# MoE expert loop: gathering the next expert pair's per-slot scales one unit earlier through a staging tile

A Trainium2 kernel in raw Bass, reviewed for correctness before it was run.

## The reference

~~~python
import jax, jax.numpy as jnp
from jax import lax
import numpy as np
D_MODEL = 1024
BATCH = 1
SEQ = 256
DEPTH = 2
DEC_BATCH = 8
DEC_SEQ = 1
PAST_LEN = 2048
PAGE_SIZE = 128
POOL_WIDTH = D_MODEL // 2
POOL_WINDOWS = (2, 4, 8, 16)
POOL_GROUPS = len(POOL_WINDOWS)
POOL_GROUP_DIM = POOL_WIDTH // POOL_GROUPS
POOL_BUF = max(POOL_WINDOWS) - 1
RET_HEADS = 8
RET_HEAD_DIM = 64
RET_WIDTH = RET_HEADS * RET_HEAD_DIM
RET_CHUNK = 128
ROPE_THETA = 10000.0
MIX_WIDTH = POOL_WIDTH + RET_WIDTH
IN_WIDTH = POOL_WIDTH + 4 * RET_WIDTH
D_FF = 2816
N_EXPERTS = 8
TOP_K = 2
D_FF_EXPERT = 1408
N_DENSE = (DEPTH + 1) // 2
N_MOE = DEPTH // 2
PLE_DIM = 256
NORM_EPS = 1e-6
kernel_name = "hymba_pool_retention_moe_step"
def rmsnorm(x, g):
    xf = x.astype(jnp.float32)
    y = xf * lax.rsqrt(jnp.mean(xf * xf, axis=-1, keepdims=True) + NORM_EPS)
    return (y * g.astype(jnp.float32)).astype(x.dtype)
def rope(x, pos):
    half = RET_HEAD_DIM // 2
    inv = ROPE_THETA ** (-jnp.arange(half, dtype=jnp.float32) / half)
    ang = pos.astype(jnp.float32)[:, None] * inv[None, :]
    cos = jnp.cos(ang)[None, :, None, :]
    sin = jnp.sin(ang)[None, :, None, :]
    xf = x.astype(jnp.float32)
    x1, x2 = xf[..., :half], xf[..., half:]
    return jnp.concatenate([x1 * cos - x2 * sin, x1 * sin + x2 * cos], axis=-1)
def pool_mixer(u, buf, pos0, w_pool, scale):
    B, L, _ = u.shape
    xp = jnp.concatenate([buf.astype(u.dtype), u], axis=1)
    c = jnp.cumsum(xp.astype(jnp.float32), axis=1)
    c = jnp.pad(c, ((0, 0), (1, 0), (0, 0)))
    end = c[:, POOL_BUF + 1:POOL_BUF + 1 + L]
    pos = pos0 + jnp.arange(L)
    means = []
    for g, w in enumerate(POOL_WINDOWS):
        sl = slice(g * POOL_GROUP_DIM, (g + 1) * POOL_GROUP_DIM)
        s = end[:, :, sl] - c[:, POOL_BUF + 1 - w:POOL_BUF + 1 - w + L, sl]
        cnt = jnp.minimum(pos + 1, w).astype(jnp.float32)[None, :, None]
        means.append(s / cnt)
    mean = jnp.concatenate(means, axis=-1)
    d = (mean - u.astype(jnp.float32)).reshape(B, L, POOL_GROUPS, POOL_GROUP_DIM)
    y = jnp.einsum('blgc,gcd->blgd', d, w_pool.astype(jnp.float32)).reshape(B, L, POOL_WIDTH)
    y = y * scale.astype(jnp.float32)
    return y, xp[:, -POOL_BUF:]
def retention(q, k, v, S0):
    B, L, H, D = q.shape
    C = RET_CHUNK if L % RET_CHUNK == 0 else L
    n = L // C
    log_g = jnp.log1p(-jnp.power(2.0, -5.0 - jnp.arange(H, dtype=jnp.float32)))
    idx = jnp.arange(C, dtype=jnp.float32)
    rel = idx[:, None] - idx[None, :]
    dmask = jnp.where(rel >= 0, jnp.exp(log_g[:, None, None] * jnp.maximum(rel, 0.0)), 0.0)
    xi = jnp.exp(log_g[None, :] * (idx[:, None] + 1.0))
    zeta = jnp.exp(log_g[None, :] * (C - 1.0 - idx)[:, None])
    g_c = jnp.exp(log_g * C)
    def to_chunks(t):
        return t.reshape(B, n, C, H, D).swapaxes(0, 1)
    def step(S, qkv):
        qc, kc, vc = qkv
        sc = jnp.einsum('bnhd,bmhd->bhnm', qc, kc) * dmask[None]
        inner = jnp.einsum('bhnm,bmhe->bnhe', sc, vc)
        cross = jnp.einsum('bnhd,bhde->bnhe', qc, S) * xi[None, :, :, None]
        S = S * g_c[None, :, None, None] + jnp.einsum('bmhd,bmhe->bhde', kc * zeta[None, :, :, None], vc)
        return S, inner + cross
    S, o = lax.scan(step, S0.astype(jnp.float32), (to_chunks(q), to_chunks(k), to_chunks(v)))
    return o.swapaxes(0, 1).reshape(B, L, H, D), S
def mixer(hn, buf, S, pos0, w_in, w_pool, pool_scale, w_o):
    B, L, _ = hn.shape
    z = jnp.einsum('bld,de->ble', hn, w_in)
    u = z[..., :POOL_WIDTH]
    q, k, v, g = jnp.split(z[..., POOL_WIDTH:], 4, axis=-1)
    pos = pos0 + jnp.arange(L)
    q = rope(q.reshape(B, L, RET_HEADS, RET_HEAD_DIM), pos)
    k = rope(k.reshape(B, L, RET_HEADS, RET_HEAD_DIM), pos) * (RET_HEAD_DIM ** -0.5)
    v = v.reshape(B, L, RET_HEADS, RET_HEAD_DIM).astype(jnp.float32)
    o, S_new = retention(q, k, v, S)
    mu = jnp.mean(o, axis=-1, keepdims=True)
    var = jnp.mean(jnp.square(o - mu), axis=-1, keepdims=True)
    o = ((o - mu) * lax.rsqrt(var + NORM_EPS)).reshape(B, L, RET_WIDTH)
    o = o * jax.nn.silu(g.astype(jnp.float32))
    pool_out, buf_new = pool_mixer(u, buf, pos0, w_pool, pool_scale)
    mix = jnp.concatenate([pool_out, o], axis=-1).astype(hn.dtype)
    return jnp.einsum('ble,ed->bld', mix, w_o), buf_new, S_new.astype(S.dtype)
def swiglu(x, wg, wu, wd):
    h = jax.nn.silu(jnp.einsum('bld,df->blf', x, wg)) * jnp.einsum('bld,df->blf', x, wu)
    return jnp.einsum('blf,fd->bld', h, wd)
def moe(x, w_router, wg, wu, wd):
    logits = jnp.einsum('bld,de->ble', x.astype(jnp.float32), w_router.astype(jnp.float32))
    vals, idx = lax.top_k(logits, TOP_K)
    wts = jax.nn.softmax(vals, axis=-1)
    gates = jnp.sum(jax.nn.one_hot(idx, N_EXPERTS, dtype=jnp.float32) * wts[..., None], axis=-2)
    y = jnp.zeros(x.shape, jnp.float32)
    for e in range(N_EXPERTS):
        y = y + gates[..., e:e + 1] * swiglu(x, wg[e], wu[e], wd[e]).astype(jnp.float32)
    return y.astype(x.dtype)
def layer(i, h, p_l, buf, S, pos0, norm1, w_in, w_pool, pool_scale, w_o, norm2,
          ffn_w_gate, ffn_w_up, ffn_w_down, moe_router, moe_w_gate, moe_w_up, moe_w_down,
          w_ple, w_ple_gate):
    mix, buf_new, S_new = mixer(rmsnorm(h, norm1[i]), buf, S, pos0, w_in[i], w_pool[i], pool_scale[i], w_o[i])
    h = h + mix
    hn = rmsnorm(h, norm2[i])
    j = i // 2
    if i % 2 == 0:
        f = swiglu(hn, ffn_w_gate[j], ffn_w_up[j], ffn_w_down[j])
    else:
        f = moe(hn, moe_router[j], moe_w_gate[j], moe_w_up[j], moe_w_down[j])
    h = h + f
    gate = jax.nn.sigmoid(jnp.einsum('bld,de->ble', h, w_ple_gate[i]).astype(jnp.float32))
    e = jnp.einsum('blp,pd->bld', p_l, w_ple[i]).astype(jnp.float32)
    h = h + (gate * e).astype(h.dtype)
    return h, buf_new, S_new
def setup_inputs(seed: int = 0) -> dict:
    key = jax.random.key(seed)
    ks = jax.random.split(key, 24)
    f32 = jnp.float32
    nrm = lambda k, s, sc: jax.random.normal(k, s, f32) * sc
    return {
        "x_prompt": nrm(ks[0], (BATCH, SEQ, D_MODEL), 1.0),
        "x_sample": nrm(ks[1], (DEC_BATCH, DEC_SEQ, D_MODEL), 1.0),
        "state_pool": nrm(ks[2], (DEPTH, DEC_BATCH, POOL_BUF, POOL_WIDTH), 1.0),
        "state_ret": nrm(ks[3], (DEPTH, DEC_BATCH, RET_HEADS, RET_HEAD_DIM, RET_HEAD_DIM), 0.5),
        "p_prompt": nrm(ks[4], (DEPTH, BATCH, SEQ, PLE_DIM), 1.0),
        "p_sample": nrm(ks[5], (DEPTH, DEC_BATCH, DEC_SEQ, PLE_DIM), 1.0),
        "norm1": 1.0 + nrm(ks[6], (DEPTH, D_MODEL), 0.05),
        "w_in": nrm(ks[7], (DEPTH, D_MODEL, IN_WIDTH), D_MODEL ** -0.5),
        "w_pool": nrm(ks[8], (DEPTH, POOL_GROUPS, POOL_GROUP_DIM, POOL_GROUP_DIM), POOL_GROUP_DIM ** -0.5),
        "pool_scale": 1.0 + nrm(ks[9], (DEPTH, POOL_WIDTH), 0.1),
        "w_o": nrm(ks[10], (DEPTH, MIX_WIDTH, D_MODEL), MIX_WIDTH ** -0.5),
        "norm2": 1.0 + nrm(ks[11], (DEPTH, D_MODEL), 0.05),
        "ffn_w_gate": nrm(ks[12], (N_DENSE, D_MODEL, D_FF), D_MODEL ** -0.5),
        "ffn_w_up": nrm(ks[13], (N_DENSE, D_MODEL, D_FF), D_MODEL ** -0.5),
        "ffn_w_down": nrm(ks[14], (N_DENSE, D_FF, D_MODEL), D_FF ** -0.5),
        "moe_router": nrm(ks[15], (N_MOE, D_MODEL, N_EXPERTS), D_MODEL ** -0.5),
        "moe_w_gate": nrm(ks[16], (N_MOE, N_EXPERTS, D_MODEL, D_FF_EXPERT), D_MODEL ** -0.5),
        "moe_w_up": nrm(ks[17], (N_MOE, N_EXPERTS, D_MODEL, D_FF_EXPERT), D_MODEL ** -0.5),
        "moe_w_down": nrm(ks[18], (N_MOE, N_EXPERTS, D_FF_EXPERT, D_MODEL), D_FF_EXPERT ** -0.5),
        "w_ple": nrm(ks[19], (DEPTH, PLE_DIM, D_MODEL), PLE_DIM ** -0.5),
        "w_ple_gate": nrm(ks[20], (DEPTH, D_MODEL, D_MODEL), D_MODEL ** -0.5),
        "final_norm": 1.0 + nrm(ks[21], (D_MODEL,), 0.05),
    }
def reference(x_prompt, x_sample, state_pool, state_ret, p_prompt, p_sample, norm1, w_in, w_pool,
              pool_scale, w_o, norm2, ffn_w_gate, ffn_w_up, ffn_w_down, moe_router, moe_w_gate,
              moe_w_up, moe_w_down, w_ple, w_ple_gate, final_norm):
    hp, hs = x_prompt, x_sample
    Bp = x_prompt.shape[0]
    pool_p, ret_p, pool_s, ret_s = [], [], [], []
    for i in range(DEPTH):
        buf0 = jnp.zeros((Bp, POOL_BUF, POOL_WIDTH), x_prompt.dtype)
        S0 = jnp.zeros((Bp, RET_HEADS, RET_HEAD_DIM, RET_HEAD_DIM), x_prompt.dtype)
        hp, bp, sp = layer(i, hp, p_prompt[i], buf0, S0, 0, norm1, w_in, w_pool, pool_scale, w_o, norm2,
                           ffn_w_gate, ffn_w_up, ffn_w_down, moe_router, moe_w_gate, moe_w_up, moe_w_down,
                           w_ple, w_ple_gate)
        hs, bs, ss = layer(i, hs, p_sample[i], state_pool[i], state_ret[i], PAST_LEN, norm1, w_in, w_pool,
                           pool_scale, w_o, norm2, ffn_w_gate, ffn_w_up, ffn_w_down, moe_router, moe_w_gate,
                           moe_w_up, moe_w_down, w_ple, w_ple_gate)
        pool_p.append(bp); ret_p.append(sp); pool_s.append(bs); ret_s.append(ss)
    y_prompt = rmsnorm(hp, final_norm)
    y_sample = rmsnorm(hs, final_norm)
    return (y_prompt, y_sample, jnp.stack(pool_p), jnp.stack(ret_p), jnp.stack(pool_s), jnp.stack(ret_s))
_drawn_inputs = setup_inputs
def setup_inputs(seed=0):
    import zlib
    import numpy as np
    out = dict(_drawn_inputs(seed))
    spreads = {}
    factors = {}
    for name, (base, spread) in spreads.items():
        noise = np.random.default_rng([zlib.crc32(name.encode()), seed]).standard_normal(out[name].shape)
        drawn = base * np.exp(spread * noise) if base else spread * noise
        out[name] = __import__('jax').numpy.asarray(drawn.astype(out[name].dtype))
    for name, factor in factors.items():
        out[name] = (out[name] * factor).astype(out[name].dtype)
    return out
~~~

## The kernel before

This version passed the check below.

Parts that the change does not touch are left out, as marked.

~~~python
from contextlib import ExitStack
import numpy as np
import concourse.bass as bass
from concourse import mybir
F32 = mybir.dt.float32
F32R = mybir.dt.float32r
I32 = mybir.dt.int32
ALU = mybir.AluOpType
ACT = mybir.ActivationFunctionType
AX_X = mybir.AxisListType.X
P = 128
D = 1024
DC = D // P
NP = 256
NS = 8
T = NP + NS
DEPTH = 2
POOL_W = 512
PC = POOL_W // P
WINDOWS = (2, 4, 8, 16)
BUF = 15
HEADS, HD = 8, 64
RC = 512 // P
IN_W = POOL_W + 4 * 512
FF = 2816
NE = 8
FE = 1408
PLE = 256
EPS = 1e-6
PAST = 2048
CAP = 128
CH = 128
STEPS = ((0, 512), (512, 512), (1024, 384))
PAD = 16
RAW = 4
SPL = 4
UNIT = 2048
AHEAD = 2
CONST = {}
# ... lines 40 to 46 left out
NCONST = _at
FIRST_CONST = P + 1
# ... lines 49 to 111 left out
Z_ORDER = ((512, "q"), (1024, "k"), (1536, "v"), (0, "u"), (2048, "g"))
W_IN = [("w_in", 0, DC, at + 256 * j, 256) for at, _ in Z_ORDER for j in range(2)]
W_O = [("w_o", 0, DC, 256 * j, 256) for j in range(4)]
PLEU = [("w_ple", 0, 2, 0, D)] + [("w_ple_gate", 0, DC, 256 * j, 256) for j in range(4)]
EC = FE // P
GROUPS = (EC + 1) // 2
# ... lines 118 to 129 left out
PART, PART_CHUNKS, PART_FULL = part_units()
PART_UNITS = len(PART)
STEP_UNITS, STEP_CHUNKS, STEP_FULL = 2 * PART_UNITS, 2 * PART_CHUNKS, 2 * PART_FULL
assert FF == 2 * FE
MOE_FIRST, MOE_EACH, MOE_TAIL = 16, 18, 2
FF_UNITS = (STEP_UNITS, MOE_FIRST + (NE - 1) * MOE_EACH + MOE_TAIL)
PLE_FULL = DC - 1 + 4
U_MIX, A_MIX, F_MIX = [0], [0], [0]
U_WO, U_FF, U_PLE, A_WO, A_FF, A_PLE, F_FF = [], [], [], [], [], [], []
# ... lines 139 to 149 left out
N_UNITS = U_MIX[DEPTH]
# ... lines 151 to 162 left out
            unit(U_WO[l] + j, [A_WO[l] + 2 * j, A_WO[l] + 2 * j + 1])
        assert count == F_FF[l]
        count += (STEP_FULL, 0)[l]
        unit(U_PLE[l], [A_PLE[l] + m for m in range(DC)])
        for j in range(4):
            unit(U_PLE[l] + 1 + j, [A_PLE[l] + 8 + 2 * j, A_PLE[l] + 9 + 2 * j])
    return table
CHUNK_FULL = chunk_table()
PARTS_AT = {0: 0, 1: 8, 2: 16, 3: 24, 5: 32}
SQUARES_AT = {0: 0, 1: 8, 3: 16, 4: 24, 6: 32}
GAIN = {0: 0, 1: 2, 3: 1}
NORM_STAGE = {(0, "norm1"): 0, (0, "norm2"): 1, (1, "norm1"): 3, (2, "norm1"): 6}
NORM_ORDER = {k: i for i, k in enumerate(NORM_STAGE)}
AFTER = [["norm1"], [], [f"rq{c}" for c in range(RC)], [], [f"rk{c}" for c in range(RC)],
         ["kt0", "kt1", "sc00", "sc01"],
         ["vt0", "vt1", "vs", "o0"], ["sc10", "sc11", "bc0", "bc1", "bc2", "bc3"],
         ["S1", "S2", "win", "tail", "o1"],
         ["qS", "wp0", "wp1", "wp2", "wp3"] + [f"mu{c}" for c in range(RC)],
         ["va"] + [f"rb{c}" for c in range(RC)]]
LAST = (["norm2"], ["tr0", "tr2", "tr4", "lg", "tr1", "lt", "tr3", "tr5", "rt", "pos", "over"])
TOKEN_ORDER = (0, 2, 4, 1, 3, 5)
SIDE = {}
_at = 0
for _l in range(DEPTH):
    for _group in AFTER + [LAST[_l]]:
        for _s in _group:
            SIDE[_l, _s] = _at
            _at += 1
SIDE[DEPTH, "norm1"] = _at
SIDE_MOE = _at
def turn_units(first):
    out = {}
    for s, (lo, n) in enumerate(STEPS):
        for half in range(2):
            out[6 * s + 2 * half] = ("moe_w_gate", 0, 4 * half, 4, lo, n, s)
            out[6 * s + 2 * half + 1] = ("moe_w_up", 0, 4 * half, 4, lo, n, s)
        ps = (s + 2) % 3
        if s or not first:
            a, n = STEPS[ps]
            out[6 * s + 4] = ("moe_w_down", int(s == 0), a // P, 2, 0, D, ps)
            out[6 * s + 5] = ("moe_w_down", int(s == 0), a // P + 2, n // P - 2, 0, D, ps)
    return out
FIRST_TURN, TURN = turn_units(True), turn_units(False)
TAIL_TURN = {4: ("moe_w_down", 0, 8, 2, 0, D, 2), 5: ("moe_w_down", 0, 10, 1, 0, D, 2)}
assert len(FIRST_TURN) == MOE_FIRST and len(TURN) == MOE_EACH and len(TAIL_TURN) == MOE_TAIL
U_MOE, U_EXP1, U_TAIL = U_FF[1], U_FF[1] + MOE_FIRST, U_PLE[1] - MOE_TAIL
def turn_events(kind, odd):
    if kind == "tail":
        return {3: [("t", 2)], 5: [("y", 0)] + [("s", m) for m in range(DC)]}
    ev = {7: [("t", 0)], 12: [("p", 0)], 13: [("t", 1)]}
    if kind != "first":
        ev |= {1: [("t", 2)], 5: [("y", 0)], 8: [("s", 1), ("s", 2)], 9: [("s", 3), ("s", 4)],
               10: [("s", 5), ("s", 6)], 11: [("s", 7)]}
        ev[7] += [("s", 0)]
    if kind == "loop" and odd:
        ev[13] += [("k", 0)]
        ev |= {15: [("g", 0), ("g", 1), ("x", 0), ("x", 1)], 16: [("x", 2), ("x", 3)]}
    return ev
TMP_STEPS = "tspxg"
def tmp_steps(kind, odd):
    return sum(ev[0] in TMP_STEPS for v in turn_events(kind, odd).values() for ev in v)
GATHERS = DC // 2
FIRST_GATHER = 2 + GATHERS
TMP_EXP1 = FIRST_GATHER + tmp_steps("first", False)
TMP_ODD, TMP_EVEN = tmp_steps("loop", True), tmp_steps("loop", False)
TMP_TAIL = TMP_EXP1 + (NE - 2) // 2 * (TMP_ODD + TMP_EVEN) + tmp_steps("last", True)
assert (TMP_ODD + TMP_EVEN) % 2 == 0
U_MOE, U_EXP1, U_TAIL = U_FF[1], U_FF[1] + MOE_FIRST, U_PLE[1] - MOE_TAIL
class Turn:
    def __init__(self, kind, pair=0, half=0):
        self.kind = kind
        self.units = {"first": FIRST_TURN, "tail": TAIL_TURN}.get(kind, TURN)
        if kind == "first":
            self.e = self.e_at = 0
            self.u = self.u_at = U_MOE
            self.k = self.k_at = FIRST_GATHER
        else:
            i = {"loop": half, "last": NE - 2, "tail": NE - 1}[kind]
            self.e_at = 1 + i
            self.u_at = U_EXP1 + MOE_EACH * i
            self.k_at = TMP_TAIL if kind == "tail" else TMP_EXP1 + i // 2 * (TMP_ODD + TMP_EVEN) + i % 2 * TMP_ODD
            self.e = pair * 2 + self.e_at
            self.u = pair * (2 * MOE_EACH) + self.u_at
            self.k = pair * (TMP_ODD + TMP_EVEN) + self.k_at
        self.pair = pair
        self.slot = self.e_at % 2
        self.events = turn_events(kind, self.slot == 1)
        self.at = {pos: n for n, pos in enumerate(sorted(self.units))}
        self.tmp = {}
        for pos in sorted(self.events):
            for ev in self.events[pos]:
                if ev[0] in TMP_STEPS:
                    self.tmp[ev] = len(self.tmp)
    def unit(self, pos):
        return self.u_at + self.at[pos], self.u + self.at[pos]
    def step(self, ev):
        return self.k_at + self.tmp[ev], self.k + self.tmp[ev]
    def gate_bank(self, s):
        return 2 * ((self.e_at + s) % 2)
    def places(self):
        return sorted(set(self.units) | set(self.events))
OVER_PE, OVER_DVE = 1 + EC + DC, 2 + EC + DC
assert 2 * MOE_EACH % RAW == 0 and 2 * MOE_EACH % SPL == 0 and NE % 2 == 0
def program(nc, t):
    with ExitStack() as ctx:
        at = [16512]
        def place(name, shape, dt=F32, offset=None):
            n = 4 * int(np.prod(shape[1:]))
            if offset is None:
                offset = at[0]
                at[0] += (n + 31) // 32 * 32
            return nc.alloc_sbuf_tensor_at(name, list(shape), dt, offset=offset)
        def sem(name):
            return ctx.enter_context(nc.semaphore(name))
# ... lines 277 to 297 left out
        wsum = place("wsum", [P, PC, PAD + T])
        v = place("v", [P, RC, T], F32, wsum_at)
        sg = place("sg", [P, RC, T])
        upad = place("upad", [P, PC, PAD + T])
        sbd = place("sbd", [P, RC, P])
        o = place("o", [P, RC, T])
        S = place("S", [P, NS, RC, HD])
        kv_at = at[0]
        kv = place("kv", [P, 2, 2, RC, HD])
        rt = place("rt", [P, 2, T], F32, kv_at)
        buf = place("buf", [NS * BUF, POOL_W])
        utail = place("utail", [BUF + NS, POOL_W], F32, kv_at)
        s2 = place("s2", [P, RC, HD])
        vs2 = place("vs2", [64, RC, HD])
        qm = place("qm", [P, NS, RC, 2])
        wpool = place("wpool", [P, PC, P])
        pin = place("pin", [P, 2, T])
        mix_at = at[0]
        mh = place("mh", [P, DC, T], F32R)
        ml = place("ml", [P, DC, T], F32R)
        assert at[0] <= 229344, at[0]
        kz = place("kz", [P, 2, 512], F32, mix_at)
        vpad = place("vpad", [P, 2, RC, 3, HD], F32, mix_at + 4096)
        sc = place("sc", [P, 2, RC, CH], F32, mix_at + 4096 + 6144)
        qxi = place("qxi", [P, RC, CH], F32, mix_at + 4096 + 6144 + 4096)
        oc = place("oc", [P, RC, T], F32, x_at)
        osq = place("osq", [P, RC, T], F32, x_at + 4 * RC * T)
        og = place("og", [P, RC, T], F32, x_at + 8 * RC * T)
        rvar = place("rvar", [HEADS, T], F32, x_at + 12 * RC * T)
        fh = place("fh", [P, EC, T], F32R, arena)
        fl = place("fl", [P, EC, T], F32R, arena + 4 * EC * T)
        tg = place("tg", [P, 2, T], F32, mix_at)
        hv = place("hv", [P, 2, T], F32, mix_at + 8 * T)
        esb = place("esb", [P, DC, T], F32, arena)
        sgp = place("sgp", [P, 2, T], F32, arena + 4 * DC * T)
        cur = [arena]
        def moe(name, shape, dt=F32):
            x = place(name, shape, dt, cur[0])
            cur[0] += (4 * int(np.prod(shape[1:])) + 31) // 32 * 32
            return x
        xth = moe("xth", [P, 3, D], F32R)
        xtl = moe("xtl", [P, 3, D], F32R)
        sgate = moe("sgate", [P, 512])
        hid = moe("hid", [P, 512])
        hh = moe("hh", [P, 4, P], F32R)
        hl = moe("hl", [P, 4, P], F32R)
        pick = moe("pick", [P, 3, 2, P], F32R)
        pickT = moe("pickT", [P, T], F32R)
        identr = moe("identr", [P, P], F32R)
        yh = moe("yh", [P, D], F32R)
        yl = moe("yl", [P, D], F32R)
        r = {n: moe("r_" + n, [P, 3, NE]) for n in
             ("lg", "eq", "key", "one", "two", "lg2", "gate", "t2", "sel", "pos", "over")}
        m1, m2, kx, dm, w1, w2 = (moe(n, [P, 3]) for n in ("m1", "m2", "kx", "dm", "w1", "w2"))
        rs = moe("rs", [P, 3])
        rslot = moe("rslot", [P, 2])
        lgs = moe("lgs", [NE, T])
        pose = moe("pose", [P, 3, 2])
        gslot = moe("gslot", [P, 1])
        over1 = moe("over1", [P, 1])
        flag = moe("flag", [1, 1], I32)
        assert cur[0] <= mix_at
        xel = moe("xel", [P, DC, 2, P], F32R)
        assert cur[0] <= mix_at + 8 * DC * T, (cur[0], mix_at)
        owt = place("owt", [P, 2, EC * P], F32, arena)
        ohid = place("ohid", [P, EC, T], F32, arena + 8 * EC * P)
        assert 8 * EC * P + 4 * EC * T <= 8 * 3 * D
        osg = place("osg", [P, T], F32, arena + 8 * 3 * D)
        orow = place("orow", [P, T], F32, arena + 8 * 3 * D + 4 * 512)
        ocol = place("ocol", [P, 3], F32, arena + 8 * 3 * D + 8 * 512)
        hg = place("hg", [P, DC, T], F32, x_at)
        xeh = place("xeh", [P, DC, 2, P], F32R, x_at + 4 * DC * T)
        BLK = ((0, P), (1, P), (2, NS))
        bank = [ctx.enter_context(nc.psum_tensor(f"bank{i}", [P, 512], F32)) for i in range(8)]
        raw_landed = [sem(f"raw_landed{i}") for i in range(RAW)]
        hi_ready, lo_ready, unit_used = sem("hi_ready"), sem("lo_ready"), sem("unit_used")
        x_in, first_in, const_in, layer_in = sem("x_in"), sem("first_in"), sem("const_in"), sem("layer_in")
        pool_kept, state_out, y_out = sem("pool_kept"), sem("state_out"), sem("y_out")
        acc_full, acc_free = sem("acc_full"), sem("acc_free")
        side_full, side_free = sem("side_full"), sem("side_free")
        part_hi, part_lo, sq_ready, ss_added = sem("part_hi"), sem("part_lo"), sem("sq_ready"), sem("ss_added")
        std_ready = sem("std_ready")
        zeroed, cosed, roped, silu_g = sem("zeroed"), sem("cosed"), sem("roped"), sem("silu_g")
        s_decayed, s_ready, qm_ready = sem("s_decayed"), sem("s_ready"), sem("qm_ready")
        qxi_ready, wsummed, d_ready = sem("qxi_ready"), sem("wsummed"), sem("d_ready")
        osq_ready, og_ready, stdv_ready = sem("osq_ready"), sem("og_ready"), sem("stdv_ready")
        s2_ready = sem("s2_ready")
        mix_hi, mix_lo = sem("mix_hi"), sem("mix_lo")
        silu_f, scaled_f, f_hi, f_lo = sem("silu_f"), sem("scaled_f"), sem("f_hi"), sem("f_lo")
        ple_hi, ple_lo, gate_ready, ge_ready = sem("ple_hi"), sem("ple_lo"), sem("gate_ready"), sem("ge_ready")
        identr_ready, moe_zeroed, hg_ready = sem("identr_ready"), sem("moe_zeroed"), sem("hg_ready")
        dm_ready, sig_ready, routed, rowstd = sem("dm_ready"), sem("sig_ready"), sem("routed"), sem("rowstd")
        xt_hi, y_ready = sem("xt_hi"), sem("y_ready")
        tmp_full, tmp_free = sem("tmp_full"), sem("tmp_free")
        sgate_ready, hid_ready, hh_ready = sem("sgate_ready"), sem("hid_ready"), sem("hh_ready")
        pose_ready, pick_ready, xe_hi = sem("pose_ready"), sem("pick_ready"), sem("xe_hi")
        y_hi, y_lo, over_ready = sem("y_hi"), sem("y_lo"), sem("over_ready")
        o_landed = [sem("o_landed0"), sem("o_landed1")]
        o_mean, o_std, o_norm = sem("o_mean"), sem("o_std"), sem("o_norm")
        o_used, o_silu, o_done, o_scaled = sem("o_used"), sem("o_silu"), sem("o_done"), sem("o_scaled")
        dve_step, pool_step = sem("dve_step"), sem("pool_step")
        def C(name, rows=P):
            a, n = CONST[name]
            return const[0:rows, a:a + n]
        ident, rot, mean = C("ident"), C("rot"), C("mean")
        decay = C("decay").rearrange("p (a c n) -> p a c n", a=2, c=RC)
        xi = C("xi").rearrange("p (c n) -> p c n", c=RC)
        wsel = C("wsel", NS * BUF).rearrange("p (g b) -> p g b", g=PC)
        def side_bank(l, name):
            return 4 + (0 if name == "over" else SIDE[l, name] % 4)
        def chunk_full(eng, n):
            by_unit, count = CHUNK_FULL[n]
            eng.wait_ge(unit_used if by_unit else acc_full, count)
        def h_final(eng, stage, m):
            if stage == 0:
                eng.wait_ge(x_in, 48)
            else:
                if stage == 5:
                    eng.wait_ge(tmp_free, TMP_TAIL + 2 + m)
                    return
                first = {1: A_WO[0], 2: A_PLE[0] - DC, 3: A_PLE[0] + DC, 4: A_WO[1],
# ... lines 419 to 511 left out
        def _(pe):
# ... lines 513 to 516 left out
            def chunk(at, n, u, k, w, m, xhi, xlo, row_ready=None):
# ... lines 518 to 520 left out
                H = whi[u % SPL][:, 0:k * w].rearrange("p (k w) -> p k w", k=k)
                L = wlo[u % SPL][:, 0:k * w].rearrange("p (k w) -> p k w", k=k)
# ... lines 523 to 670 left out
            def tmp_bank(off, k):
                if off >= 2:
                    pe.wait_ge(tmp_free, k - 1)
                return bank[6 + off % 2]
            def gather_rstd(a, off, k, count):
# ... lines 676 to 689 left out
            def run_turn(turn):
                e = turn.e
                for pos in turn.places():
                    if pos in turn.units:
# ... lines 694 to 696 left out
                        H = whi[off % SPL][:, 0:n * w].rearrange("p (k w) -> p k w", k=n)
                        L = wlo[off % SPL][:, 0:n * w].rearrange("p (k w) -> p k w", k=n)
                    if pos in turn.units and name != "moe_w_down":
                        if pos == 0:
                            pe.wait_ge(tmp_free, turn.k)
                        if pos % 6 == 0 and not (turn.kind == "first" and s < 2):
                            pe.wait_ge(hid_ready, e * 3 + (s - 1))
                        b = bank[turn.gate_bank(s) + pos % 2][:, 0:w]
                        for kc in range(n):
                            X, Y = xeh[:, k0 + kc, turn.slot, :], xel[:, k0 + kc, turn.slot, :]
# ... lines 707 to 710 left out
                    elif pos in turn.units:
                        if pos % 6 == 4:
                            pe.wait_ge(tmp_free, turn.step(("t", s))[1] + 1)
                            if s == 0 and turn.kind == "first":
                                pe.wait_ge(side_free, SIDE_MOE)
                            if s == 0 and turn.kind != "first":
                                pe.wait_ge(y_lo, e * 2)
                        for i2 in range(n):
                            f = k0 + i2
                            X, Y = hh[:, f - 4 * s, :], hl[:, f - 4 * s, :]
# ... lines 721 to 730 left out
                    for ev in turn.events.get(pos, []):
                        kind, i2 = ev
                        if kind == "t":
                            off, k = turn.step(ev)
                            b = tmp_bank(off, k)
                            pe.wait_ge(hid_ready, e * 3 + (i2 + 1 - 3 * (i2 == 2)))
                            for c in range(STEPS[i2][1] // P):
                                mm = pe.transpose(b[:, c * P:(c + 1) * P], hid[:, c * P:(c + 1) * P], ident)
                            mm.then_inc(tmp_full, 1)
                        elif kind == "s":
                            off, k = turn.step(ev)
                            b = tmp_bank(off, k)
                            if i2 == 0:
# ... lines 744 to 747 left out
                        elif kind == "p":
                            off, k = turn.step(ev)
                            b = tmp_bank(off, k)
                            for j, w in BLK:
# ... lines 752 to 756 left out
                        elif kind == "x":
                            off, k = turn.step(ev)
                            gather(i2, off, k)
                        elif kind == "g":
                            off, k = turn.step(ev)
                            gather_rstd(i2, off, k, turn.pair + 2)
            def over_expert(e):
# ... lines 764 to 782 left out
            for l in range(DEPTH):
# ... lines 784 to 790 left out
                for first_row in (0, PC):
                    for m in range(4):
                        u, n = U_WO[l] + m // 2, A_WO[l] + m
                        H = whi[u % SPL][:, :].rearrange("p (k w) -> p k w", k=DC)
                        L = wlo[u % SPL][:, :].rearrange("p (k w) -> p k w", k=DC)
# ... lines 796 to 817 left out
                else:
# ... lines 819 to 830 left out
                    run_turn(Turn("tail"))
                    pe.wait_ge(hid_ready, 3 * NE)
                    pe.wait_ge(tmp_free, TMP_TAIL + 1 + DC)
                    with pe.If(pe.value_load(flag[0:1, 0:1], min_val=0, max_val=2 * T) > 0):
                        pe.matmul(bank[3][:, 0:T], mean, ssum[:, :], start=True, stop=True).then_inc(o_mean, 1)
# ... lines 836 to 848 left out
        def _(act):
# ... lines 850 to 897 left out
            def wait_step(turn, ev):
                off, k = turn.step(ev)
                act.wait_ge(tmp_full, k + 1)
                return bank[6 + off % 2]
            def run_turn(turn):
                e = turn.e
                for pos in turn.places():
# ... lines 905 to 907 left out
                    if pos % 6 == 3 and pos in turn.units:
# ... lines 909 to 912 left out
                        b = bank[turn.gate_bank(s)]
                        act.activation(sgate[:, 0:n], b[:, 0:n], ACT.Silu, scale=rslot[:, turn.slot:turn.slot + 1]).then_inc(sgate_ready, 1)
                    for ev in turn.events.get(pos, []):
                        kind, i = ev
# ... lines 917 to 1022 left out
        def _(dve):
            steps = 0
            def step(ins):
                nonlocal steps
                steps += 1
# ... lines 1028 to 1075 left out
            def side_step(l, name):
# ... lines 1077 to 1114 left out
                elif name == "S2":
                    dve.wait_ge(side_free, SIDE[l, "S1"] + 1)
                    for hp in range(2):
                        rows = slice(hp * HD, (hp + 1) * HD)
                        decay_c = C("gchunk")[rows, :].unsqueeze(2).to_broadcast([HD, RC, HD])
                        step(dve.tensor_tensor(s2[rows, :, :], sbd[rows, :, rows], decay_c, ALU.mult))
                        last = dve.tensor_tensor(s2[rows, :, :], s2[rows, :, :],
                                                 b[rows, :].rearrange("p (c n) -> p c n", c=RC)[:, :, rows], ALU.add)
# ... lines 1123 to 1175 left out
            def pool_diff(l, g):
                dve.wait_ge(wsummed, PC * l + g + 1)
                dve.wait_ge(side_free, SIDE[l, "win"] + 1)
                early = C("early").rearrange("p (g n) -> p g n", g=PC)[:, g, :]
                step(dve.tensor_tensor(wsum[:, g, PAD:2 * PAD], wsum[:, g, PAD:2 * PAD], early, ALU.mult))
                dve.scalar_tensor_tensor(out=wsum[:, g, PAD:], in0=wsum[:, g, PAD:], scalar=1.0 / WINDOWS[g],
                                         in1=upad[:, g, PAD:], op0=ALU.mult, op1=ALU.subtract).then_inc(d_ready, 1)
# ... lines 1183 to 1196 left out
            def best(src, top, out):
                tie = C("tie").unsqueeze(1).to_broadcast([P, 3, NE])
                step(dve.tensor_reduce(top[:, :], src[:, :, :], AX_X, ALU.max))
                step(dve.tensor_tensor(r["eq"][:, :, :], src[:, :, :], bc(top), ALU.is_equal))
                step(dve.tensor_tensor(r["key"][:, :, :], r["eq"][:, :, :], tie, ALU.mult))
                step(dve.tensor_reduce(kx[:, :], r["key"][:, :, :], AX_X, ALU.max))
                step(dve.tensor_tensor(out[:, :, :], r["key"][:, :, :], bc(kx), ALU.is_equal))
            def route():
                dve.tensor_copy(lgs[:, :], side(1, "lg")[0:NE, 0:T]).then_inc(side_free, 1)
# ... lines 1206 to 1212 left out
                best(r["lg"], m1, r["one"])
                step(dve.scalar_tensor_tensor(out=r["lg2"][:, :, :], in0=r["one"][:, :, :], scalar=-3.0e38,
                                              in1=r["lg"][:, :, :], op0=ALU.mult, op1=ALU.add))
                best(r["lg2"], m2, r["two"])
                step(dve.tensor_tensor(r["sel"][:, :, :], r["one"][:, :, :], r["two"][:, :, :], ALU.add))
                dve.tensor_tensor(r["sel"][:, :, :], r["sel"][:, :, :],
                                  C("valid").unsqueeze(2).to_broadcast([P, 3, NE]), ALU.mult).then_inc(routed, 1)
# ... lines 1220 to 1224 left out
                b = side(1, "pos")
                step(dve.scalar_tensor_tensor(out=r["t2"][:, :, :], in0=b[:, 0:3 * NE].rearrange("p (a n) -> p a n", a=3),
                                              scalar=1.0, in1=r["sel"][:, :, :], op0=ALU.add, op1=ALU.mult))
                dve.tensor_scalar(r["pos"][:, :, :], r["t2"][:, :, :], -1.0, None, ALU.add).then_inc(side_free, 1)
                dve.wait_ge(side_free, SIDE[1, "pos"] + 1)
                picks(0, 1)
                step(dve.tensor_tensor(dm[:, :], m1[:, :], m2[:, :], ALU.subtract))
                dve.tensor_tensor(dm[:, :], dm[:, :], rs[:, :], ALU.mult).then_inc(dm_ready, 1)
            def gates():
                dve.wait_ge(sig_ready, 1)
                step(dve.tensor_tensor(r["gate"][:, :, :], r["one"][:, :, :], bc(w1), ALU.mult))
                step(dve.tensor_tensor(r["t2"][:, :, :], r["two"][:, :, :], bc(w2), ALU.mult))
                dve.tensor_tensor(r["gate"][:, :, :], r["gate"][:, :, :], r["t2"][:, :, :], ALU.add).then_inc(routed, 1)
                dve.wait_ge(routed, 2)
                step(dve.tensor_scalar(r["key"][:, :, :], r["pos"][:, :, :], float(CAP), None, ALU.is_ge))
                dve.tensor_tensor(r["over"][:, :, :], r["key"][:, :, :], r["gate"][:, :, :], ALU.mult)
                dve.tensor_reduce(over1[:, :], r["key"][:, :, :].rearrange("p a n -> p (a n)"), AX_X, ALU.add).then_inc(over_ready, 1)
            def picks(e, count):
                pos = r["pos"][:, :, e:e + 2] if isinstance(e, int) else r["pos"][:, :, bass.ds(e, 2)]
                dve.tensor_copy(pose[:, :, :], pos).then_inc(pose_ready, 1)
                dve.wait_ge(pose_ready, count)
                dve.tensor_tensor(pick[:, :, :, :].rearrange("p j a n -> p (j a) n"),
                                  C("iota").unsqueeze(1).to_broadcast([P, 6, P]),
                                  pose[:, :, :].rearrange("p j a -> p (j a)").unsqueeze(2).to_broadcast([P, 6, P]),
                                  ALU.is_equal).then_inc(pick_ready, 1)
            def wait_step(turn, ev):
                off, k = turn.step(ev)
                dve.wait_ge(tmp_full, k + 1)
                return bank[6 + off % 2]
            def gathered(i, b, count):
                dve.wait_ge(xe_hi, count)
                dve.tensor_tensor(xel[:, 2 * i:2 * i + 2, :, :].rearrange("p c a s -> p (c a s)"), b[:, :],
                                  xeh[:, 2 * i:2 * i + 2, :, :].rearrange("p c a s -> p (c a s)").bitcast(F32),
                                  ALU.subtract).then_inc(tmp_free, 1)
            def run_turn(turn):
                e = turn.e
                for pos in turn.places():
                    if pos in turn.units:
                        i = turn.at[pos]
                        lo(turn.u_at + i + AHEAD, turn_cols(turn, i + AHEAD), turn.u + i + AHEAD)
                    if turn.kind == "first" and pos == 6:
                        dve.tensor_copy(flag[:, :], side(1, "over")[0:1, 0:1]).then_inc(side_free, 1)
                    if pos % 6 == 3 and pos in turn.units:
                        s = pos // 6
                        n = STEPS[s][1]
                        dve.wait_ge(sgate_ready, e * 3 + (s + 1))
                        b = bank[turn.gate_bank(s) + 1]
                        dve.scalar_tensor_tensor(out=hid[:, 0:n], in0=b[:, 0:n], scalar=rslot[:, turn.slot:turn.slot + 1],
                                                 in1=sgate[:, 0:n], op0=ALU.mult, op1=ALU.mult).then_inc(hid_ready, 1)
                    for ev in turn.events.get(pos, []):
                        kind, i = ev
                        if kind == "t":
                            b = wait_step(turn, ev)
                            n = STEPS[i][1]
                            dve.wait_ge(hh_ready, e * 3 + (i + 1 - 3 * (i == 2)))
                            dve.tensor_tensor(hl[:, 0:n // P, :].rearrange("p c s -> p (c s)"), b[:, 0:n],
                                              hh[:, 0:n // P, :].rearrange("p c s -> p (c s)").bitcast(F32),
                                              ALU.subtract).then_inc(tmp_free, 1)
                        elif kind == "y":
                            for half in range(2):
                                dve.wait_ge(y_hi, e * 2 + (half - 1))
                                dve.scalar_tensor_tensor(out=yl[:, half * 512:(half + 1) * 512], in0=bank[4 + half][:, :],
                                                         scalar=gslot[:, 0:1],
                                                         in1=yh[:, half * 512:(half + 1) * 512].bitcast(F32),
                                                         op0=ALU.mult, op1=ALU.subtract).then_inc(y_lo, 1)
                        elif kind == "s":
                            b = wait_step(turn, ev)
                            dve.tensor_tensor(h[:, i, :], h[:, i, :], b[:, 0:T], ALU.add).then_inc(tmp_free, 1)
                        elif kind == "p":
                            b = wait_step(turn, ev)
                            dve.tensor_copy(pickT[:, :], b[:, 0:T])
                            gate = b[:, 272 + e:273 + e] if isinstance(e, int) else b[:, bass.ds(e + 272, 1)]
                            dve.tensor_copy(gslot[:, :], gate).then_inc(tmp_free, 1)
                        elif kind == "g":
                            b = wait_step(turn, ev)
                            dve.wait_ge(hid_ready, e * 3 + 3)
                            dve.tensor_copy(rslot[:, i:i + 1], b[:, 0:1]).then_inc(tmp_free, 1)
                        elif kind == "k":
                            picks(e + 1, turn.pair + 2)
                        elif kind == "x":
                            gathered(i, wait_step(turn, ev), turn.pair * GATHERS + (GATHERS + i + 1))
            def over_expert(e):
                dve.tensor_copy(ocol[:, :].unsqueeze(2), r["over"][:, :, bass.ds(e, 1)]).then_inc(o_done, 1)
                dve.wait_ge(o_used, e * OVER_PE + 1)
                dve.tensor_copy(orow[:, :], bank[2][:, 0:T]).then_inc(o_done, 1)
                for i in range(EC):
                    dve.wait_ge(o_silu, e * EC + (i + 1))
                    dve.tensor_tensor(ohid[:, i, :], osg[:, :], bank[1][:, 0:T], ALU.mult).then_inc(o_done, 1)
                for m in range(DC):
                    dve.wait_ge(o_used, e * OVER_PE + (EC + m + 2))
                    dve.tensor_tensor(osg[:, :], bank[0][:, 0:T], orow[:, :], ALU.mult).then_inc(o_scaled, 1)
                    dve.wait_ge(o_scaled, e * DC + (m + 1))
                    dve.tensor_tensor(h[:, m, :], h[:, m, :], osg[:, :], ALU.add).then_inc(o_done, 1)
            for m in range(DC):
                finish(0, m)
            lo(0, cols[0])
            lo(1, cols[1])
            for l in range(DEPTH):
                for j in range(10):
                    ahead(U_MIX[l] + j)
                    if j == 0:
                        side_step(l, "norm1")
                    for c in (2 * j, 2 * j + 1):
                        z_chunk(l, c)
                    for name in AFTER[j]:
                        if name == "norm1":
                            continue
                        if name in ("rq0", "wp0"):
                            dve.wait_ge(const_in, 64)
                        if name == "wp0":
                            for g in range(PC):
                                pool_diff(l, g)
                        side_step(l, name)
                    if j == 6:
                        dve.tensor_tensor(qxi[:, :, :], qk[:, 0, :, CH:2 * CH], xi, ALU.mult).then_inc(qxi_ready, 1)
                for name in AFTER[10]:
                    side_step(l, name)
                mix_part(l, RC - 1)
                dve.wait_ge(ple_hi, l + 1)
                dve.tensor_tensor(pl[:, :, :], pin[:, :, :], ph[:, :, :].bitcast(F32), ALU.subtract).then_inc(ple_lo, 1)
                for j in range(4):
                    ahead(U_WO[l] + j)
                    for m in (2 * j, 2 * j + 1):
                        add_h(A_WO[l] + m, m)
                        if l:
                            dve.wait_ge(acc_free, A_WO[1] + m + 1)
                            dve.tensor_scalar(hg[:, m, :], h[:, m, :], gains[:, 3, m:m + 1], None, ALU.mult).then_inc(hg_ready, 1)
                    if l and j == 2:
                        dve.wait_ge(state_out, 128)
                        for i in (0, 2, 4):
                            token_lo(i)
                    if l == 0:
                        for m in (2 * j, 2 * j + 1):
                            finish(1, m)
                if l == 0:
                    feed_forward()
                else:
                    route()
                    for a in range(2):
                        dve.wait_ge(tmp_full, a + 1)
                        dve.tensor_copy(rslot[:, a:a + 1], bank[6 + a][:, 0:1]).then_inc(tmp_free, 1)
                    for i in range(GATHERS):
                        dve.wait_ge(tmp_full, i + 3)
# ... lines 1368 to 1403 left out
        def _(pool):
            steps = 0
            def step(ins):
                nonlocal steps
                steps += 1
# ... lines 1409 to 1428 left out
            for l in range(DEPTH):
# ... lines 1430 to 1466 left out
                for g in range(PC):
                    src, width = upad[:, g, :], 1
                    to_tmp = g % 2 == 1
                    while width < WINDOWS[g]:
# ... lines 1471 to 1478 left out
                        else:
                            step(ins)
                        src, to_tmp = dst, not to_tmp
                pool.wait_ge(side_free, SIDE[l, "S2"] + 1)
# ... lines 1483 to 1512 left out
_OUTS = {"y": [P, DC, T], "new_pool_prompt": [DEPTH, 1, BUF, POOL_W],
         "new_ret_prompt": [DEPTH, 1, HEADS, HD, HD], "new_pool_sample": [DEPTH, NS, BUF, POOL_W],
         "new_ret_sample": [DEPTH, NS, HEADS, HD, HD]}
def kernel(**inputs):
# ... lines 1517 to 1537 left out
    t = {k: nc.dram_tensor(f"in_{k}", list(x.shape), F32, kind="ExternalInput").ap() for k, x in arrays.items()}
    t |= {k: nc.dram_tensor(f"out_{k}", s, F32, kind="ExternalOutput").ap() for k, s in _OUTS.items()}
# ... lines 1540 to 1545 left out
~~~

## The change

In every odd turn of the expert loop the kernel gathers the per-slot reciprocal norms for the next two experts into `rslot`, which the current expert still uses for its last step. The change moves the two "g" events from position 15 to position 14 and lets VectorE drop their results into a new tile, `rnext`, without waiting for the current expert. `rslot` is refreshed from `rnext` in one copy at the first "x" event, after the last hidden step of the current expert. The temporary PSUM banks are thereby freed sooner.

~~~diff
--- before.py
+++ after.py
@@ -215,9 +215,9 @@
                10: [("s", 5), ("s", 6)], 11: [("s", 7)]}
         ev[7] += [("s", 0)]
     if kind == "loop" and odd:
         ev[13] += [("k", 0)]
-        ev |= {15: [("g", 0), ("g", 1), ("x", 0), ("x", 1)], 16: [("x", 2), ("x", 3)]}
+        ev |= {14: [("g", 0), ("g", 1)], 15: [("x", 0), ("x", 1)], 16: [("x", 2), ("x", 3)]}
     return ev
 TMP_STEPS = "tspxg"
 def tmp_steps(kind, odd):
     return sum(ev[0] in TMP_STEPS for v in turn_events(kind, odd).values() for ev in v)
@@ -350,8 +350,9 @@
              ("lg", "eq", "key", "one", "two", "lg2", "gate", "t2", "sel", "pos", "over")}
         m1, m2, kx, dm, w1, w2 = (moe(n, [P, 3]) for n in ("m1", "m2", "kx", "dm", "w1", "w2"))
         rs = moe("rs", [P, 3])
         rslot = moe("rslot", [P, 2])
+        rnext = moe("rnext", [P, 2])
         lgs = moe("lgs", [NE, T])
         pose = moe("pose", [P, 3, 2])
         gslot = moe("gslot", [P, 1])
         over1 = moe("over1", [P, 1])
@@ -1296,13 +1297,16 @@
                             gate = b[:, 272 + e:273 + e] if isinstance(e, int) else b[:, bass.ds(e + 272, 1)]
                             dve.tensor_copy(gslot[:, :], gate).then_inc(tmp_free, 1)
                         elif kind == "g":
                             b = wait_step(turn, ev)
-                            dve.wait_ge(hid_ready, e * 3 + 3)
-                            dve.tensor_copy(rslot[:, i:i + 1], b[:, 0:1]).then_inc(tmp_free, 1)
+                            dve.tensor_copy(rnext[:, i:i + 1], b[:, 0:1]).then_inc(tmp_free, 1)
                         elif kind == "k":
                             picks(e + 1, turn.pair + 2)
                         elif kind == "x":
+                            if i == 0:
+                                dve.wait_ge(tmp_free, turn.step(("g", 1))[1] + 1)
+                                dve.wait_ge(hid_ready, e * 3 + 3)
+                                dve.tensor_copy(rslot[:, :], rnext[:, :])
                             gathered(i, wait_step(turn, ev), turn.pair * GATHERS + (GATHERS + i + 1))
             def over_expert(e):
                 dve.tensor_copy(ocol[:, :].unsqueeze(2), r["over"][:, :, bass.ds(e, 1)]).then_inc(o_done, 1)
                 dve.wait_ge(o_used, e * OVER_PE + 1)
~~~

## The check

The check is the build for the chip, then a run in the instruction-level simulator with its race detector on. The run must end, and the outputs must be finite and agree with the reference within bounds. The ways it can end:

A. it passes
B. a data race: two accesses to the same memory (SBUF, PSUM or DRAM) that nothing orders, a PSUM bank conflict among them
C. a semaphore race: a wait that different increments can meet, or an increment or clear that is not ordered with a wait and can change what the wait sees
D. deadlock or hang: instructions wait on each other for ever, whether the build finds the cycle, the simulator stops, or the run times out
E. NaN or inf turns up in an output or on the way
F. wrong values: finite, but they differ from the reference by more than the check allows
G. a read of memory that was never written or still holds another tile's data, or an access out of bounds
H. the build refuses the kernel: no space, an operand or instruction that the hardware rules do not allow, or a check of the builder such as low-precision accumulation
I. the chip stops the program with an error

## The review, before the run

**Step numbering.** The "g" events move from the head of position 15 to position 14, and nothing else sits at 14. The sorted order of temporary steps is therefore unchanged: t2, t0, s0..s7, p, t1, g0, g1, x0..x3. `TMP_ODD` stays 18 and `TMP_EVEN` 12. `ev |= {14: ...}` overwrites no key. Position 14 is already a weight unit, so `places()` does not grow.

**Banks 6 and 7.** For expert 1, `k_at` is 6 + 3 = 9. That puts p at 19, t1 at 20, g0 at 21, g1 at 22 and x0 at 23. `tmp_bank` waits for `k - 1`:
- g0 needs `tmp_free` 20, so p is freed.
- g1 needs 21, so t1 is freed.
- x0 needs 22, so g0 is freed.

Each bank is drained before it is written again.

**Deadlock.** At position 14 PE needs `pick_ready >= pair + 2`. VectorE produces that in `picks` at position 13, after t1, which needs only PE and ScalarE work of position 13. VectorE's g waits at 14 follow `lo` for the unit at 16, and the unit at 15 had its `lo` at 13. Apart from the `hi_ready` wait in `lo`, VectorE at 14 therefore waits only on PE at 14, and PE at 14 waits on nothing later. PE at 15 no longer depends on the hidden step in order to free the g banks.

**pick reuse.** `picks` overwrites `pick` after VectorE has passed its p event, which waited on `tmp_full` from PE's p event. This is unchanged.

**rnext, write then read on VectorE.** The Trainium skill's page "VectorE: DVE Perf Modes" says same-engine order does not make a read after a write safe. The code adds `dve.wait_ge(tmp_free, turn.step(("g", 1))[1] + 1)`, which is 23 for expert 1 and exactly the increment of g1's copy. All the shown `tmp_free` increments come from VectorE in step order, so no other increment can satisfy it early. g0 is older and is covered too. The next pair's write of `rnext` comes two turns later, with PE round trips between.

**rslot, old readers.** ScalarE reads it at position 15 (s = 2) and signals `sgate_ready`. VectorE waits on that, computes `hid`, then waits `hid_ready >= e * 3 + 3` before the copy. For e = 1 this is 6, the third increment of expert 1. The units branch runs before the events at position 15, so the increment has already been issued.

**rslot, new readers.** This place deserves the least trust, because `dve.tensor_copy(rslot[:, :], rnext[:, :])` carries no increment.
- The next VectorE instruction that increments is the subtraction in `gathered(0, ...)`, which raises `tmp_free` to 24.
- PE opens the next turn with `pe.wait_ge(tmp_free, turn.k)`, which is 27 for expert 2, before the first gate matmul.
- ScalarE's `Silu` must follow those matmuls, and VectorE's own scalar read follows `sgate_ready`.

The copy is thus ordered, provided a later VectorE completion covers an earlier one. The passing version already relies on this: `pickT` is written without an increment and only the following `gslot` copy raises `tmp_free`.

**Space and aliasing.** `rnext` takes 32 bytes. The MoE tiles before `xel` grow from 48,096 to 48,128 bytes. If the arena starts at `qk`, which is not shown, `mix_at` lies 48,704 bytes in, so the assert keeps 576 bytes. `xel` then ends about 7,616 bytes into `mh`, still in the chunk it touched before. The tiles that shift lie over `pin`, which was read before the `w_o` units.

**Shapes, initialisation and numerics.** g0 and g1 write both columns of `rnext` on all 128 partitions. The copy is [128, 2] fp32 to fp32 from partition 0. The values are unchanged.

**Register waits.** Two `hid_ready` waits become one, plus one `tmp_free` wait in a form already used elsewhere. The loop gains none.

Chances: A 91, B 4, C 0.5, D 1.5, E 0.5, F 1, G 0.5, H 1, I 0.
Forecast: A

## The result

The version passed the check.

## Which parts matter

Each of these was run through the same check:

- the change without its part at lines 219 to 219 (from `ev |= {15: [("g", 0), ("g", 1), ("x", 0), ("x", 1)], 16: [("x", 2), ("`) of the kernel before: passed the check
- the change without its part at lines 1300 to 1301 (from `dve.wait_ge(hid_ready, e * 3 + 3)`) of the kernel before: deadlocked ("DeadlockException: Deadlock detected! / simulate(): machine quiescent with 31 timeline(s) still parked — deadlock: /   core 0 I-10168: parked on SemWait { wait: SyncWait { sync_type: semaphore, id: 115, ant_name: Some("acc_free"), wait_mode: sem_ge_imm, wait_value: Some(133), wait_reg: None }, receive_overhead_ns: 8 }")
- the change without its part at lines 1305 to 1305 (from `gathered(i, wait_step(turn, ev), turn.pair * GATHERS + (GATHERS + i + `) of the kernel before: gave wrong values ("output 0 (1, 256, 1024): relative error 6.133e-02 (under 2e-2 is asked for); farthest at (0, 208, 945): 0.14141790568828583 for -0.8183295130729675 / output 1 (8, 1, 1024): relative error 7.753e-02 (under 2e-2 is asked for); farthest at (3, 0, 442): -0.3835441768169403 for 0.1259540617465973 / output 2 (2, 1, 15, 512): relative error 2.182e-06 (under 2e-2 is asked for); farthest at (0, 0, 1, 80): 3.086517333984375 for 3.0865373611450195")

## Why

The version holds because, although it moves the read of the scales out of PSUM ahead of the last hidden step, it keeps the overwrite of `rslot` behind that step. The partial runs show that the refresh copy is needed, and that the move to position 14 deadlocks while the "g" branch keeps its old wait and its old copy into `rslot`.

**The wait taken out of "g".** In program order on VectorE, position 14 comes before position 15, where the third hidden step runs and raises `hid_ready`. Before the change, "g" was also at 15. The units branch stood ahead of it, so `hid_ready, e * 3 + 3` had already been issued.

With "g" at 14 and the old wait kept, the waiter stands at 14 and the holder at 15 of the same instruction stream. For expert 1 the wait asks for 6. By position 14, expert 0 has given 3 and expert 1 has given 2, so the count is 5. VectorE would wait for its own later instruction. The run without the part at lines 1300 to 1301 deadlocked, which agrees. The parked wait in its message names `acc_free`, so the self-wait is read from the code. The message does not state it.

**The refresh.** `dve.tensor_copy(rslot[:, :], rnext[:, :])` is the only place where the loop gives `rslot` the next pair's scales. The run without the part at line 1305 still filled `rnext` but left `rslot` as it was. From expert 2 on, the hidden steps used the scales of experts 0 and 1. The values stayed finite and were wrong: relative errors 6.133e-02 and 7.753e-02 in the two token outputs, while output 2 stayed at 2.182e-06.

**The position itself.** With the "g" events left at 15 and the staging tile kept, the run passed. The move to 14 is therefore not needed for right values. The order of temporary steps is the same in both forms, so the bank parities and `tmp_free` counts do not change.

**Write of `rnext`, then its read.** Both are on VectorE. `dve.wait_ge(tmp_free, turn.step(("g", 1))[1] + 1)` asks for 23 for expert 1, and the copy of g1 (step 22) raises `tmp_free` to exactly that. A wait one lower would be met by g0's copy. Column 1 would then rest on the `hid_ready` wait that follows, whose increment comes from a VectorE instruction at position 15, after g1's copy (not run).

**`rslot` against its old readers.** ScalarE's `Silu` reads `rslot` before it raises `sgate_ready`. VectorE waits on that before computing `hid`. The refresh then waits for `hid_ready, e * 3 + 3`, which that computation raises. Placing the refresh at position 14 would have put it ahead of these reads (not run).

**`rslot` against its new readers.** The refresh has no increment. The subtraction in `gathered(0, ...)` follows it on VectorE and raises `tmp_free` to 24 for expert 1. PE waits for `turn.k`, which is 27 for expert 2, before the first gate matmul, and `Silu` depends on those matmuls. The full version passed with the race detector on, so the check accepts this order.

**Not settled.** No run removed either of the two new waits alone, so neither is shown to be necessary. No timing is shown, so any gain from freeing the banks sooner is open.

## On a chip

The simulator accepts the unmarked copy into `rslot` as finished once a later VectorE instruction signals. The Trainium skill's page "VectorE: DVE Perf Modes" reports stale same-engine reads without a semaphore, and none after one intervening VectorE operation. It gives no measurement for another engine reading such a copy, so nothing shown settles that case on a chip.

## The review in hindsight

The forecast was right. The deciding step was the deadlock paragraph: "VectorE at 14 therefore waits only on PE at 14, and PE at 14 waits on nothing later." That holds only because the `hid_ready` wait left the "g" branch, and the run that kept the wait deadlocked.

The review did not say this outright. It touched on the wait's removal in "Two `hid_ready` waits become one" and in "PE at 15 no longer depends on the hidden step in order to free the g banks", but did not note that the old wait at position 14 would ask for 6 when VectorE itself had issued 5. That count would have shown the removal to be required by the move.

Its tracing of `rslot` from the copy through `tmp_free` 24 and 27 to the next `Silu` was sound. It rightly marked the unmarked copy as the place to trust least and named the `pickT` precedent that supports it.

## What to carry to other kernels

When an operation is moved earlier in an engine's program, list each wait it carries and find where the matching increment is issued. If that increment now comes later on the same engine and no other increment can make up the count, the wait can never be met; the run with the old wait kept deadlocked, which agrees. When a staging tile takes over the early write, check that a copy into the live tile remains, after the last old reader and before the first new one. Leaving it out gave finite but wrong values.
